# A change to a kernel

A Trainium2 kernel in Tile. Each change is traced through the code before it is run; then its result is given, and at the end why.

## The inputs

From the reference program:

~~~python
D_MODEL = 1024
BATCH = 1
SEQ = 512
DEPTH = 2
GLA_HEADS = 4
GLA_DK = 64
GLA_DV = 128
GLA_GATE_RANK = 16
GLA_GATE_TEMP = 16.0
GLA_CHUNK = 64
NSA_HEADS = 8
NSA_KV_GROUPS = 2
NSA_HPG = NSA_HEADS // NSA_KV_GROUPS
NSA_DH = 64
NSA_CMP_BLOCK = 32
NSA_CMP_STRIDE = 16
NSA_CMP_HIDDEN = 128
NSA_SEL_BLOCK = 64
NSA_TOPN = 16
NSA_WINDOW = 512
NSA_QBLOCK = 128
NSA_BRANCHES = 3
SGU_WIDTH = 2 * D_MODEL
SGU_GROUPS = 8
SGU_CHUNK = 128
FFN_HIDDEN = 4 * D_MODEL
NORM_EPS = 1e-6
NEG_BIG = -1e30
POS_BIG = 1e30
EVEN_PROJ_SIZES = (GLA_HEADS * GLA_DK, GLA_HEADS * GLA_DK, GLA_HEADS * GLA_DV, GLA_GATE_RANK, GLA_HEADS * GLA_DV, NSA_HEADS * NSA_DH, NSA_KV_GROUPS * NSA_DH, NSA_KV_GROUPS * NSA_DH, NSA_KV_GROUPS * NSA_DH, NSA_KV_GROUPS * NSA_DH, NSA_KV_GROUPS * NSA_DH, NSA_KV_GROUPS * NSA_DH, NSA_HEADS * NSA_BRANCHES)
EVEN_PROJ_WIDTH = sum(EVEN_PROJ_SIZES)
EVEN_MIX_WIDTH = GLA_HEADS * GLA_DV + NSA_HEADS * NSA_DH
DEPTH_2 = 1
HEAD_DIM = 64
N_HEADS_B = 4
def setup_inputs(seed=0):
    out = dict(first_inputs(seed))
    for name, value in second_inputs(seed + 1).items():
        if name != "x":
            out[name + "_2"] = value
    return out
def setup_inputs(seed=0):
    import zlib
    import numpy as np
    out = dict(_drawn_inputs(seed))
    spreads = {}
    factors = {'nsa_gate_b': 4.701,
     'o_ln_g': 3.8,
     'o_ln_b': 8.0,
     'b_ada_2': 6.216,
     'norm_mix_2': 8.0,
     'norm_ffn_2': 8.0,
     'norm_final_2': 2.781}
    for name, (base, spread) in spreads.items():
        noise = np.random.default_rng([zlib.crc32(name.encode()), seed]).standard_normal(out[name].shape)
        drawn = base * np.exp(spread * noise) if base else spread * noise
        out[name] = jnp.asarray(drawn.astype(out[name].dtype))
    for name, factor in factors.items():
        out[name] = (out[name] * factor).astype(out[name].dtype)
    return out
~~~

## The kernel

This version passes the check below. Parts that the changes do not touch are left out, as marked.

~~~python
from contextlib import ExitStack, nullcontext
import numpy as np
import concourse.bacc as _bacc
import concourse.bass as bass
import concourse.tile as tile
from concourse import mybir
from concourse.bass_utils import run_bass_kernel_spmd
F32 = mybir.dt.float32
F32R = mybir.dt.float32r
BF = mybir.dt.bfloat16
U32 = mybir.dt.uint32
AF = mybir.ActivationFunctionType
ALU = mybir.AluOpType
AX = mybir.AxisListType
PSUM = bass.MemoryType.PSUM
P = 128
T = 512
NT = 4
# ... lines 19 to 22 left out
E_GQ, E_GK, E_GV, E_GLR, E_GR, E_NQ = 0, 256, 512, 1024, 1040, 1552
E_KC, E_VC, E_KS, E_VS, E_KW, E_VW, E_NG = 2064, 2192, 2320, 2448, 2576, 2704, 2832
# ... lines 25 to 30 left out
def plan():
    u = []
    def fm(tag, name, layer, cols, k0=0, kc=KD):
        u.append((tag, name, layer, k0, kc, np.asarray(cols)))
# ... lines 35 to 44 left out
    tm = np.concatenate([_r(E_VS), _r(E_VW), _r(E_NG, 24), _r(E_GLR, 16)])
    for k0, kc in ((0, 3), (3, 3), (6, 2)):
# ... lines 47 to 137 left out
WMAX = 1024
HALVES = ((0, 256), (256, 512))
def build_consts():
    i = np.arange(P)
    q, k = i[:, None], i[None, :]
    parts = {}
# ... lines 144 to 159 left out
    for name, a in parts.items():
        a = np.asarray(a, np.float32).reshape(P, -1)
        off[name] = (n, a.shape[1])
        cols.append(a)
# ... lines 164 to 170 left out
VEC_SIZES.update(ln_g=16, ln_b=16, nmix=8, nffn=8, nfin=8, b_ada=48, bf=4,
                 gn=4, ngb=24, posk=16, posv=16, w2k=128, w2v=64)
VEC_OFF = {}
_n = 0
for _k, _v in VEC_SIZES.items():
# ... lines 176 to 182 stand in the diff
    def norm(a0, b0, a1, b1, d0, e0, c1, d1, e1):
        return (((a0, 0), (b0, 0), (99, 0)), ((a1, 1), (b1, 1), (d0, 0), (e0, 0), (c1, 1)), ((d1, 1), (e1, 1)))
    k0, k1 = (tuple((k, i) for k in range(KD)) for i in range(2))
# ... lines 186 to 194 left out
class Kernel:
# ... lines 196 to 199 left out
        self.pbufs = {}
# ... lines 201 to 206 left out
    def unit(self, tag):
        nc = self.nc
        t, _, _, _, kc, cols = self.plan[self.pos]
# ... lines 210 to 212 left out
        raw, hi, lo = (self.turned(r).tile([P, WMAX], dt, tag="w", name=f"w{r}{self.pos}")
# ... lines 214 to 222 left out
    def split(self, hi, lo, src):
        self.nc.scalar.copy(hi, src)
        self.nc.vector.tensor_tensor(lo, src, hi.bitcast(F32), ALU.subtract)
    def mm3(self, out, s, m, start, stop):
        mm = self.nc.tensor.matmul
        mm(out, s[0], m[0], start=start, stop=False)
        mm(out, s[0], m[1], start=False, stop=False)
        self.gemm = mm(out, s[1], m[0], start=False, stop=stop).ins
    def bank(self, ps, name, tag=None):
        if tag is None:
            self.turn = (self.turn + 1) % 2
            tag = "go"[self.turn] if self.wide else "g"
        return ps.tile([P, T], F32, tag=tag, name=f"{name}{self.pos}", bufs=self.pbufs[tag])
    def fm_unit(self, w, x, ps):
        kc, n = w[0].shape[1], w[0].shape[2]
# ... lines 238 to 243 left out
    def fm(self, tag, x):
        return next(self.fm_unit(self.unit(tag), x, self.ps))
    def head(self, tag, x, tm=False, more=()):
        ps = self.ps
        ws, extra = [], []
        outs = [self.bank(ps, f"h{j}_", "go"[j % 2]) for j in range(4)]
        outs += [self.bank(ps, f"h{j}_", "s") for j in range(4, 4 + len(more))]
        def step(i):
            t0, t1 = HALVES[i]
            n = KD if more else KD - 2 * i
            order = [(k, j) for k in range(n) for j in range(4)]
            order += [(k, j) for j in range(4) for k in range(n, KD)]
            for k, j in order:
                while len(ws) < 4:
                    ws.append(self.unit(tag))
                w = [ws[k // 2][e][:, k % 2] for e in range(2)]
                if not tm:
                    self.mm3(outs[j][:, t0:t1], tuple(w[e][:, j * P:(j + 1) * P] for e in range(2)),
                             (x[0][:, k, t0:t1], x[1][:, k, t0:t1]), k == 0, k == KD - 1)
                    yield 1
                elif j < 2:
                    c = 2 * i + j
                    self.mm3(outs[c], tuple(x[e][:, k, c * P:(c + 1) * P] for e in range(2)), w, k == 0, k == KD - 1)
                    yield 2
            for j, t in enumerate(more):
                if i == 0:
                    extra.append(self.unit(t))
                for k in range(KD):
                    self.mm3(outs[4 + j][:, t0:t1], tuple(w[:, k] for w in extra[j]), (x[0][:, k, t0:t1], x[1][:, k, t0:t1]),
                             k == 0, k == KD - 1)
                    yield 1
        return outs, step
    def tail(self, parts, evac):
        first = min(p[2] for p in parts)
        def step(i):
# ... lines 279 to 306 left out
        for at, part in sorted(events, key=lambda e: e[0]):
# ... lines 308 to 312 left out
    def tm(self, tag, x, ksplit, n, cls=False, pairs=((0, 1), (2, 3))):
        ws = [self.unit(tag) for _ in ksplit]
        for pair in pairs:
            outs = {i: self.bank(self.ps, f"t{i}_") for i in pair}
            k = 0
            for w, kc in zip(ws, ksplit):
                for kk in range(kc):
                    for i in pair:
                        if cls:
                            s = tuple(x[j][:, k].rearrange("p (l r) -> p r l", r=4)[:, i] for j in range(2))
                        else:
                            s = tuple(x[j][:, k, i * P:(i + 1) * P] for j in range(2))
                        self.mm3(outs[i][:, :n], s, (w[0][:, kk], w[1][:, kk]), k == 0, k == KD - 1)
                    k += 1
            for i in pair:
                yield i, outs[i]
    def stat_add(self, ss, src, j, last=KD - 1):
# ... lines 330 to 336 left out
        if j < last:
            nc.gpsimd.tensor_tensor(ss["acc"], ss["acc"], sq, ALU.add)
            return
        with self.tc.high_priority(URGENT):
            nc.vector.tensor_tensor(ss["acc"], ss["acc"], sq, ALU.add)
    def stat_sum(self, ss):
# ... lines 343 to 351 stand in the diff
        nc = self.nc
        n = out.shape[1]
        t = self.small.tile([P, NT], F32, tag="ph", name="ph", bufs=3)
        nc.vector.tensor_scalar(t[:, :n], src, mul, add, ALU.mult, ALU.add)
        nc.gpsimd.tensor_tensor(out, t[:, :n], self.mhalf[:, :n], ALU.pow)
    def col_to_bc(self, o, cols):
        for i in range(cols.shape[1]):
            self.mark = self.nc.tensor.matmul(o[:, i * P:(i + 1) * P], cols[:, i:i + 1].to_broadcast([P, P]), self.ident,
                                              start=True, stop=True).ins
    def rstd(self, ss):
        col = self.small.tile([P, 2], F32, tag="rcol", name="rcol", bufs=4)
        with self.tc.high_priority(URGENT):
            self.pow_half(col, ss["ps"], 1.0 / D, EPS)
# ... lines 365 to 369 left out
    def vec(self, name, i=None):
        o, n = VEC_OFF[name]
        if i is not None:
            o, n = o + i, 1
        return self.vecs[:, o:o + n] if o < NVEC else self.vecs0[:, o - NVEC:o - NVEC + n]
    def cst(self, name):
        o, n = self.coff[name]
        if o < NCONST:
            return self.consts[:, o:o + n]
        return self.consts0[:, o - NCONST:o - NCONST + n]
    def region(self, pool, dt=F32R):
        return pool.tile([P, KD, T], dt, tag="a", name=f"a{self.pos}")
    def pair(self, pool):
        return self.region(pool), self.region(pool)
# ... lines 384 to 387 left out
    def bridge(self, m, gname, ss, s2, x, nxt, rb, col, i):
# ... lines 389 to 392 left out
        _, b = self.rstd(ss)
# ... lines 394 to 397 left out
                t = self.tmp.tile([P, 256], F32, tag="pn", name="pn")
# ... lines 399 to 412 left out
    def shifted(self, x, b, g, sh, i):
        nc = self.nc
        t0, t1 = HALVES[i]
        for k in range(KD):
            yield
            s = self.mod[:, sh * 8 + k:sh * 8 + k + 1]
            t = self.tmp.tile([P, 256], F32, tag="pn", name="mi")
            nc.vector.scalar_tensor_tensor(t, self.h[:, k, t0:t1], g[:, k:k + 1], b, ALU.mult, ALU.mult)
            nc.scalar.activation(x[0][:, k, t0:t1], t, AF.Identity, bias=s)
            nc.vector.scalar_tensor_tensor(x[1][:, k, t0:t1], t, s, x[0][:, k, t0:t1].bitcast(F32), ALU.add, ALU.subtract)
    def boundary(self, tail, bridge, head, where):
        for _ in tail(0):
            pass
        b = [bridge(i) for i in range(2)]
        for step, events in zip((tail(1), head(0), head(1)), where):
            self.woven(step, [(at, b[i]) for at, i in events])
    def run(self):
        tc, nc, a = self.tc, self.nc, self.a
# ... lines 431 to 439 stand in the diff
            self.tmp = pool("tmp", 2)
            self.rings = {r: [pool("w" + r, n)] * n for r, n in RINGS[0]}
            self.A = pool("A", 2)
# ... lines 443 to 447 left out
            self.ident = self.cst("ident")
            self.ones = cp.tile([P, P], F32, name="ones")
            nc.vector.memset(self.ones, 1.0)
            self.mhalf = cp.tile([P, NT], F32, name="mhalf")
            nc.vector.memset(self.mhalf, -0.5)
            self.identb = cp.tile([P, P], BF, name="identb")
# ... lines 454 to 459 stand in the diff
            self.hp = pool("hp", reuse_waits="tile")
            self.mp = pool("mp", reuse_waits="tile")
            self.B = pool("B", 2, reuse_waits="tile")
            self.h = self.hp.tile([P, KD, T], F32, name="h")
            nc.scalar.dma_start(self.h, a["xT"])
            m = self.region(self.mp, F32)
            ss = self.stats()
            def evac0(j, i, o):
                t0, t1 = HALVES[i]
                nc.scalar.copy(m[:, j, t0:t1], o)
                self.stat_add(ss[i], o, j)
            o = self.fm("eo", cat)
            for i, (t0, t1) in enumerate(HALVES):
                evac0(0, i, o[:, t0:t1])
            tail = self.tail([([self.unit("eo") for _ in range(7)], cat, 1)], evac0)
# ... lines 475 to 477 left out
            tail, ss = self.mixer2(tail, m, post, ss)
            self.swiglu(tail, ss)
            assert self.pos == len(self.plan)
# ... lines 481 to 486 stand in the diff
            x = self.pair(self.A)
            self.consts0 = nb.tile([P, a["consts"].shape[1] - NCONST], F32, name="consts0")
            self.vecs0 = nb.tile([P, a["vecs"].shape[1] - NVEC], F32, name="vecs0")
            qs = nb.tile([P, 2, 4, T], F32R, name="qs")
            khh = [[nb.tile([P, T], F32R, name=f"khh{i}{g}") for g in range(2)] for i in range(2)]
            klo = [[nb.tile([P, T], F32R, name=f"klo{i}{g}") for g in range(2)] for i in range(2)]
            ntm = nb.tile([P, NT, 40], F32, name="ntm")
            vhl = nb.tile([P, NT, 4, P], F32R, name="vhl")
            hid = [nb.tile([P, 2, 32], F32, name=f"hidg{i}") for i in range(2)]
            kc = [nb.tile([P, 64], F32R, name=f"kc{i}") for i in range(2)]
            vcmp = [nb.tile([P, 2, 4, 64], F32R, name=f"vcmp{e}") for e in range(2)]
            zero = nb.tile([P, 32], F32, name="zero")
            nc.gpsimd.memset(zero, 0.0)
# ... lines 500 to 506 stand in the diff
                    if k < 2:
                        first.append(self.unit(("kc", "vc")[k]))
                nc.sync.dma_start(self.consts, a["consts"][:, :NCONST])
# ... lines 510 to 512 left out
                for k in range(KD):
                    self.scaled(x, xin[:, k], k, self.vec("ng00", k), 0, T)
                    for i, (t0, t1) in enumerate(HALVES):
# ... lines 516 to 522 stand in the diff
                for i, (t0, t1) in enumerate(HALVES):
                    self.stat_sum(ss[i])
                    c, b = self.rstd(ss[i])
                    nc.vector.tensor_copy(col[:, 2 * i:2 * i + 2], c)
                    nc.scalar.copy(rb[:, t0:t1], b)
                stk = []
                for i, o in enumerate(outs):
                    t = cb.tile([P, T], F32, name=f"cT{i}")
                    nc.vector.tensor_mul(t, o, rb)
# ... lines 532 to 535 left out
                    stk.append(s)
                def compressed(i):
                    blk = cb.tile([P, 16, 2, 31], F32, name=f"blk{i}")
                    pos = self.vec("posk" if i == 0 else "posv")
                    v = stk[i].rearrange("p g (n s) -> p s g n", s=16)
                    for half in range(2):
                        for g in range(2):
# ... lines 543 to 549 stand in the diff
                    nc.gpsimd.memset(hid[i], 0.0)
                    self.gelu(hid[i][:, :, 0:31], hp[:, :62], cb)
                for i in range(6):
                    if i >= 4:
                        compressed(i - 4)
# ... lines 555 to 557 left out
                    for g in range(2):
                        u, v = (slice(e * 64, e * 64 + 64) for e in (g, 1 - g))
                        t = cb.tile([P, T], F32, tag="qt", name="qt", bufs=3)
                        if i < 4:
                            nc.vector.scalar_tensor_tensor(t[u], o[u], 0.125, rb[u], ALU.mult, ALU.mult)
                        else:
                            nc.vector.tensor_mul(t[u], o[u], rb[u])
                        nc.scalar.dma_start(t[v], t[u])
                        hi = qs[:, g, i] if i < 4 else khh[i - 4][g]
                        nc.scalar.copy(hi, t)
                        if i < 4:
                            nc.vector.tensor_tensor(qs[v, g, i], t[v], hi[v].bitcast(F32), ALU.subtract)
                        else:
                            nc.vector.tensor_tensor(klo[i - 4][g], t, hi.bitcast(F32), ALU.subtract)
                for i, o in self.tm("ntm", x, (3, 3, 2), 296):
                    t = cb.tile([P, 256], F32, tag="qt", name="vt", bufs=3)
                    nc.scalar.activation(t, o[:, :256], AF.Copy, scale=col[:, i:i + 1])
# ... lines 575 to 581 stand in the diff
                    nc.scalar.copy(kc[g][:, :32], o[:, g * 32:g * 32 + 32])
                    u, v = (slice(e * 64, e * 64 + 64) for e in (g, 1 - g))
                    nc.vector.tensor_tensor(kc[g][u, 32:], o[u, g * 32:g * 32 + 32], kc[g][u, :32].bitcast(F32), ALU.subtract)
# ... lines 585 to 591 stand in the diff
                                         start=True, stop=True)
                for i in range(4):
                    r = slice(32 * i, 32 * i + 32)
                    self.split(vcmp[0][r, :, i], vcmp[1][r, :, i], o[r, :128].rearrange("p (g d) -> p g d", g=2))
            wk = ctx.enter_context(tc.tile_pool(name="nwk", bufs=3, reuse_waits="tile"))
# ... lines 597 to 613 stand in the diff
        t = pool.tile([P, 62], F32, tag="ge", name="ge", bufs=2)
        nc.scalar.activation(t, z, AF.Square)
        nc.vector.tensor_scalar(t, t, 0.044715, 1.0, ALU.mult, ALU.add)
        nc.vector.tensor_mul(t, t, z)
        nc.scalar.activation(t, t, AF.Exp, scale=-2.0 * float(np.sqrt(2.0 / np.pi)))
        nc.vector.tensor_scalar_add(t, t, 1.0)
        nc.vector.reciprocal(t, t)
        nc.vector.tensor_tensor(out, t.rearrange("p (g n) -> p g n", g=2), z.rearrange("p (g n) -> p g n", g=2), ALU.mult)
    def scores(self, s, q, hh, lo, stop):
        mm = self.nc.tensor.matmul
        mm(s, q, hh, start=True, stop=False)
        mm(s, q, lo, start=False, stop=stop)
    def nsa_attention(self, qs, khh, klo, ntm, vhl, kc, vcmp, nb, wk, ob):
        nc = self.nc
        st = nb
        gt = nb.tile([P, NT, 24], F32, name="gates")
        nc.vector.tensor_tensor(gt, ntm[:, :, 0:24], self.vec("ngb").unsqueeze(1).to_broadcast([P, NT, 24]), ALU.add)
        nc.scalar.activation(gt, gt, AF.Exp, scale=-1.0)
        nc.vector.tensor_scalar_add(gt, gt, 1.0)
# ... lines 633 to 716 stand in the diff
                    lo = (h % 2) * 64
                    t = ob[lo:lo + 64, h // 2]
# ... lines 719 to 724 stand in the diff
        for kb in range(nk):
            nc.tensor.transpose(pt[:, kb * P:(kb + 1) * P], p[:, kb * P:(kb + 1) * P], self.ident)
        n = nk * P
        if eng % 2 == 0:
            nc.scalar.copy(pts[:, :n], pt[:, :n])
        else:
            nc.vector.tensor_copy(pts[:, :n], pt[:, :n])
        for kb in range(nk):
            nc.tensor.matmul(o, pts[:, kb * P:(kb + 1) * P], v(kb), start=kb == 0, stop=kb == nk - 1)
    def log_sigmoid(self, out, z, wk, n):
        nc = self.nc
        t = wk.tile([P, n], F32, tag="b" if n == T else "a", name="ls1", bufs=2 if n == T else 1)
        u = wk.tile([P, n], F32, tag="b", name="ls2", bufs=2 if n == T else 1)
        nc.vector.tensor_scalar(u, z, 0.0, None, ALU.min)
        nc.vector.scalar_tensor_tensor(t, u, 2.0, z, ALU.mult, ALU.subtract)
        nc.scalar.activation(t, t, AF.Exp)
        nc.scalar.activation(t, t, AF.Ln, bias=self.ones[:, 0:1])
        nc.vector.tensor_tensor(out, u, t, ALU.subtract)
    def gla(self, x, col, rb, ntm, gb, wk):
        nc, a = self.nc, self.a
        gk = gb.tile([P, 2, T], F32, name="gk")
        gq = gb.tile([P, 4, T], F32, name="gq")
        nc.gpsimd.memset(gq, 0.0)
        wg = gb.tile([17, 256], F32, name="wg")
        nc.gpsimd.dma_start(wg, a["wgate"])
        rs = gb.tile([P, NT, T], F32, tag="gv", name="reset")[:, 0]
        nc.gpsimd.memset(rs, 1.0)
        nc.gpsimd.memset(rs.rearrange("p (n s) -> p n s", s=64)[:, :, 0:1], 0.0)
        at = gb.tile([P, NT, P], F32, name="at")
        nc.gpsimd.memset(at, 0.0)
# ... lines 755 to 790 stand in the diff
            t = wk.tile([P, T], F32, tag="b", name="e1")
            nc.vector.tensor_tensor(t.rearrange("p (n s) -> p n s", s=64), last.to_broadcast([P, 8, 64]), b3, ALU.subtract)
            nc.scalar.activation(t, t, AF.Exp, scale=1.0 / 16.0)
            nc.vector.tensor_mul(t, t, gk[:, i])
            o = self.bank(self.ps, "ktp", "g")
            for c in range(NT):
                nc.tensor.transpose(o[:, c * P:(c + 1) * P], t[:, c * P:(c + 1) * P], self.ident)
            nc.vector.tensor_copy(ktok[:, :, i], o.rearrange("p (c d) -> p c d", c=NT))
            t = wk.tile([P, T], F32, tag="b", name="e2")
            nc.scalar.activation(t, b[:, i], AF.Exp, scale=1.0 / 16.0)
            for e in range(2):
                r = slice(e * 64, e * 64 + 64)
                nc.vector.tensor_mul(gq[r, 2 * i + e], gq[r, 2 * i + e], t[r])
# ... lines 804 to 865 stand in the diff
            wk = ctx.enter_context(tc.tile_pool(name=f"fw{l}", bufs=3, reuse_waits="tile"))
            if l == 0:
                self.ada = ctx.enter_context(tc.tile_pool(name="ada", bufs=2, reuse_waits="tile"))
            x = self.pair(self.B)
            rb = self.rb_tile()
            outs, head = self.head("w1", x, more=("w1",) * 2)
            s2 = self.stats(ss)
            self.boundary(tail, lambda i: self.bridge(m, post, ss[i], s2, x, f"ng{l}2", rb, None, i), head, PLACES[f"ffn{l}"])
            m = self.region(self.mp, F32)
            def w1():
                y = self.region(self.A)
# ... lines 877 to 908 left out
        for _ in range(units):
# ... lines 910 to 915 left out
    def modulation(self, step):
# ... lines 917 to 926 left out
        lo, hi = (48 * (step + i - 1) // 7 for i in range(2))
# ... lines 928 to 932 left out
    def sgu(self, tail, m, post, ss):
        tc, nc, a = self.tc, self.nc, self.a
        with ExitStack() as ctx:
            vp = ctx.enter_context(tc.tile_pool(name="vp", bufs=1, reuse_waits="tile"))
            wk = ctx.enter_context(tc.tile_pool(name="gw", bufs=2, reuse_waits="tile"))
            x = self.pair(self.B)
            rb = self.rb_tile()
            col = vp.tile([P, NT], F32, name="colg")
            outs, head = self.head("sv", x, tm=True)
# ... lines 942 to 950 left out
            stats = vp.tile([P, NT, 4, 6], F32, name="bst")
# ... lines 952 to 957 left out
            rs = vp.tile([P, NT], F32, name="rs")
# ... lines 959 to 1013 left out
    def mixer2(self, tail, m, post, ss):
        tc, nc, a = self.tc, self.nc, self.a
        slopes = [2.0 ** (-8.0 * h / 12.0) for h in range(1, 13)]
        with ExitStack() as ctx:
            vp = ctx.enter_context(tc.tile_pool(name="v2", bufs=1, reuse_waits="tile"))
            wk = ctx.enter_context(tc.tile_pool(name="wk2", bufs=2, reuse_waits="tile"))
            st = ctx.enter_context(tc.tile_pool(name="st2", bufs=4, reuse_waits="tile"))
# ... lines 1021 to 1031 left out
            outs, head = self.head("kq", x, more=("ka",) * 2)
# ... lines 1033 to 1048 left out
            def kq(k, q):
                r = self.region(self.A)
                ks, qs = [], []
# ... lines 1052 to 1062 left out
            def scores(s, q, k, lo, i0, n, k0, stop=True):
                r = slice(lo, lo + 64)
                q = tuple(t[r, i0:i0 + P] for t in q)
                k = tuple(t[r, k0:k0 + n] for t in k)
                mm = nc.tensor.matmul
                mm(s, q[0], k[0], start=True, stop=False)
                mm(s, q[0], k[1], start=False, stop=False)
                mm(s, q[1], k[0], start=False, stop=stop)
# ... lines 1071 to 1109 left out
            pairs = {}
# ... lines 1111 to 1118 left out
            SM = [None] + [vp.tile([P, 4, 4], F32, name=f"SM{g}") for g in (1, 2)]
# ... lines 1120 to 1122 left out
            def classes():
                for g in (1, 2):
                    dist = self.cst(f"dist{g}")
                    for hh in range(4):
                        h = 4 * g + hh
                        lo = (h % 2) * 64
# ... lines 1129 to 1138 left out
                        for r in range(4):
                            nc.scalar.activation(p[:, r * P:(r + 1) * P], L[:, r], AF.Exp, bias=MX[g][:, r, hh:hh + 1],
                                                 accum_out=SM[g][:, r, hh:hh + 1])
                        pts = wk.tile([P, T], F32, tag="pts", name="pts12")
# ... lines 1143 to 1151 left out
            def natural():
                dist = self.cst("dist0")
                for i in range(NT):
# ... lines 1155 to 1157 left out
                    ks, qs = pairs["a"]
# ... lines 1159 to 1161 left out
                    for h in range(4):
# ... lines 1163 to 1167 left out
                        nc.scalar.activation(p[:, :n], L[:, :n], AF.Exp, bias=nat[:, i, 256 + h:257 + h],
                                             accum_out=nat[:, i, 260 + h:261 + h])
# ... lines 1170 to 1174 left out
            def merge():
# ... lines 1176 to 1210 left out
                for c in range(2):
# ... lines 1212 to 1215 left out
                    lo = ya[1][:, c].rearrange("p (l r) -> p r l", r=4)
# ... lines 1217 to 1220 left out
            def forgetting():
                for h in range(4):
                    lo = (h % 2) * 64
                    if h % 2 == 0:
                        ob = vp.tile([P, NT, 264], F32, tag="nat", name="ob2")[:, :, :P]
# ... lines 1226 to 1230 left out
                    sums = st.tile([P, NT], F32, tag="sums", name="sumsf")
# ... lines 1232 to 1243 left out
                        mx = st.tile([P, 1], F32, tag="mx", name="mxf")
# ... lines 1245 to 1287 left out
        ss = self.stats()
# ... lines 1289 to 1298 left out
    def swiglu(self, tail, ss):
        tc, nc = self.tc, self.nc
        with ExitStack() as ctx:
            wk = ctx.enter_context(tc.tile_pool(name="w3", bufs=3, reuse_waits="tile"))
# ... lines 1303 to 1361 left out
    for _, name, layer, k0, kc, cols in plan():
        w = i[name][layer][k0 * P:(k0 + kc) * P]
        c0, n = int(cols[0]), len(cols)
# ... lines 1365 to 1406 left out
~~~

## The check

Each version is built for the chip and then run in the instruction-level simulator with its race detector on. The run must end, and the outputs must be finite and agree with the reference within bounds. A version can fail by a data race, a semaphore race, a deadlock, NaN or inf, wrong values, a read of memory that it has not written, or a refusal by the build. The simulator fills memory that was never written with NaN and refuses most reads of bytes that still belong to an earlier tile. Tile gives a tile its slot at its first write; tiles of one tag take their slots in the order in which the code first writes them, while other ready work may be reordered; a deadlock over slots is found when the kernel is built.

## Change 1, to the kernel above

~~~diff
--- before.py
+++ after.py
@@ -176,7 +176,8 @@
     VEC_OFF[_k] = (_n, _v)
     _n += _v
 NVEC = VEC_OFF["gn"][0]
-SEQUENCE = "gnnnnn" + "gn" * 13 + "0gn1gn2gn3"
+SEQUENCE = ("Acgc AcgTc AgTCgP ATgP AgTgP AgTgP ATgP ATgP AgTPg ATgP0 A0TgP0 AT1P1 ATgP12 AT2P2 ATgP03 A1T3Ps2 sT3P s3Ps"
+            .replace(" ", ""))
 RINGS = (("raw", 3), ("hi", 4), ("lo", 4)), (("hi", 3), ("lo", 3))
 URGENT = 300
 def bridge_places():
@@ -343,9 +344,9 @@
         for i in range(2):
             self.mark = self.nc.tensor.matmul(ss["ps"][:, i:i + 1], ss["acc"][:, i * P:(i + 1) * P], self.ones[:, 0:1],
                                               start=True, stop=True).ins
-    def stats(self, ss=None):
+    def stats(self, ss=None, tags="ss"):
         if ss is None:
-            n = [self.bank(self.ps, f"n{i}_", "s") for i in range(2)]
+            n = [self.bank(self.ps, f"n{i}_", tags[i]) for i in range(2)]
             return [{"n": t, "ps": t[:, 256:258], "tag": ""} for t in n]
         return [{"n": s["n"], "ps": s["n"][:, 258:260], "tag": "b"} for s in ss]
     def pow_half(self, out, src, mul, add):
@@ -431,9 +432,6 @@
         with ExitStack() as ctx:
             def pool(name, bufs=1, **kw):
                 return ctx.enter_context(tc.tile_pool(name=name, bufs=bufs, **kw))
-            self.ps = pool("ps", 2, space=PSUM)
-            for tag, n in (("g", 2), ("o", 2), ("s", 4)):
-                self.pbufs[tag] = n
             cp = pool("const")
             self.small = pool("small", 2)
             self.rbp = pool("rbp", 1)
@@ -454,6 +452,8 @@
             self.causb = cp.tile([P, P], BF, name="causb")
             self.mod = cp.tile([P, 48], F32, name="mod")
             cat = self.layer0_mix()
+            self.ps = pool("ps", 2, space=PSUM, reuse_waits="tile")
+            self.pbufs = {"g": 2, "o": 2, "s": 4}
             self.wide = True
             for r, n in RINGS[1]:
                 self.rings[r] = self.rings[r] + [pool(f"w{r}2", n, reuse_waits="tile")] * n
@@ -481,6 +481,8 @@
     def layer0_mix(self):
         tc, nc, a = self.tc, self.nc, self.a
         with ExitStack() as ctx:
+            self.ps = ctx.enter_context(tc.tile_pool(name="ps0", bufs=1, space=PSUM))
+            self.pbufs = {"g": 2, "o": 1, "a": 1, "b": 1, "x": 1, "y": 1, "c": 1}
             nb = ctx.enter_context(tc.tile_pool(name="nsa", bufs=1))
             col = nb.tile([P, NT], F32, name="col0")
             rb = self.rb_tile()
@@ -500,7 +502,7 @@
             with ExitStack() as cctx:
                 cb = cctx.enter_context(tc.tile_pool(name="cmp", bufs=1))
                 xin = cb.tile([P, KD, T], F32, name="xin")
-                ss = self.stats()
+                ss = self.stats(tags="xy")
                 first = []
                 for k, n in ((0, 1), (1, 1), (2, 2), (4, 2), (6, 2)):
                     nc.sync.dma_start(xin[:, k:k + n], a["xT"][:, k:k + n])
@@ -516,7 +518,7 @@
                         self.stat_add(ss[i], xin[:, k, t0:t1], k)
                 nc.vector.tensor_copy(self.identb, self.ident)
                 nc.vector.tensor_copy(self.causb, self.cst("causneg"))
-                outs = [self.bank(self.ps, f"kvc{i}", "o") for i in range(2)]
+                outs = [self.bank(self.ps, f"kvc{i}", "ab"[i]) for i in range(2)]
                 for k in range(KD):
                     for w, o in zip(first, outs):
                         self.mm3(o, (w[0][:, k], w[1][:, k]), (x[0][:, k], x[1][:, k]), k == 0, k == KD - 1)
@@ -543,7 +545,7 @@
                             nc.vector.tensor_tensor(
                                 blk[:, 8 * half:8 * half + 8, g], v[:, 0:16:2, g, half:half + 31],
                                 pos[:, 8 * half:8 * half + 8].unsqueeze(2).to_broadcast([P, 8, 31]), ALU.add)
-                    hp = self.bank(self.ps, "hid", "s")
+                    hp = self.bank(self.ps, "hid", "xy"[i])
                     for l in range(16):
                         nc.tensor.matmul(hp[:, :62], w1[i][:, l], blk[:, l].rearrange("p g n -> p (g n)"),
                                          start=l == 0, stop=l == 15)
@@ -575,7 +577,7 @@
                     nc.scalar.activation(ntm[:, i], o[:, 256:296], AF.Copy, scale=col[:, i:i + 1])
                     t = t.rearrange("p (b d) -> p b d", b=4)
                     self.split(vhl[:, i, :, 0:64], vhl[:, i, :, 64:128], t)
-                o = self.bank(self.ps, "kcp", "s")
+                o = self.bank(self.ps, "kcp", "x")
                 for g in range(2):
                     nc.tensor.matmul(o[:, g * 32:g * 32 + 32], self.vec("w2k"), hid[0][:, g], start=True, stop=True)
                 for g in range(2):
@@ -585,7 +587,7 @@
                     nc.vector.tensor_copy(kc[g][v, 32:], zero[v])
                 for e in range(2):
                     nc.gpsimd.memset(vcmp[e].bitcast(F32), 0.0)
-                o = self.bank(self.ps, "vcp", "s")
+                o = self.bank(self.ps, "vcp", "y")
                 for g in range(2):
                     for i in range(4):
                         nc.tensor.matmul(o[32 * i:32 * i + 32, g * 64:(g + 1) * 64], hid[1][:, g], self.vec("w2v"),
@@ -597,17 +599,19 @@
             ob = wk.tile([P, 4, T], F32, name="ob", bufs=1)
             gb = ctx.enter_context(tc.tile_pool(name="gla", bufs=1, reuse_waits="tile"))
             gw = ctx.enter_context(tc.tile_pool(name="glw", bufs=2, reuse_waits="tile"))
-            gla = self.gla(x, col, rb, ntm, gb, gw)
-            nsa = self.nsa_attention(qs, khh, klo, ntm, vhl, kc, vcmp, nb, wk, ob)
-            cat = None
+            gla, heads = self.gla(x, col, rb, ntm, gb, gw)
+            parts = dict(zip("cCATP", self.nsa_attention(qs, khh, klo, ntm, vhl, kc, vcmp, nb, wk, ob)))
+            parts["g"] = gla
+            parts.update(zip("0123", heads))
+            def pairs():
+                for c in range(4):
+                    self.split(self.cat[0][:, 4 + c], self.cat[1][:, 4 + c], ob[:, c])
+                    yield
+            parts["s"] = pairs()
+            self.cat = None
             for step in SEQUENCE:
-                if step == "g":
-                    cat = next(gla)
-                elif step == "n":
-                    next(nsa)
-                else:
-                    c = int(step)
-                    self.split(cat[0][:, 4 + c], cat[1][:, 4 + c], ob[:, c])
+                next(parts[step])
+            cat = self.cat
         return cat
     def gelu(self, out, z, pool):
         nc = self.nc
@@ -633,84 +637,104 @@
         nc.vector.reciprocal(gt, gt)
         g3 = gt.rearrange("p t (h b) -> p t h b", b=3)
         pcs = []
-        for i in range(NT):
-            p = wk.tile([P, 8, 32], F32, tag="p", name="pc", bufs=5)
-            pcs.append(p.rearrange("p h c -> p (h c)"))
-            neg = self.cst("cneg").rearrange("p (t c) -> p t c", t=NT)[:, i]
-            msk = self.cst("cmask").rearrange("p (t c) -> p t c", t=NT)[:, i]
+        def compressed():
+            for i in range(NT):
+                p = wk.tile([P, (2 + i // 2) * P], F32, tag=f"p{1 + i // 2}", name="pc", bufs=2)
+                p = p[:, :256].rearrange("p (h c) -> p h c", h=8)
+                pcs.append(p.rearrange("p h c -> p (h c)"))
+                neg = self.cst("cneg").rearrange("p (t c) -> p t c", t=NT)[:, i]
+                msk = self.cst("cmask").rearrange("p (t c) -> p t c", t=NT)[:, i]
+                for g in range(2):
+                    s = self.bank(self.ps, "sc", "g")
+                    for j in range(4):
+                        nc.tensor.matmul(s[:, j * 64:(j + 1) * 64], qs[:, g, j, i * P:(i + 1) * P], kc[g], start=True, stop=True)
+                    sp = s[:, :256].rearrange("p (h e c) -> p h e c", h=4, e=2)
+                    pg = p[:, 4 * g:4 * g + 4]
+                    nc.vector.tensor_tensor(pg, sp[:, :, 0], neg.unsqueeze(1).to_broadcast([P, 4, 32]), ALU.add)
+                    nc.vector.tensor_tensor(pg, pg, sp[:, :, 1], ALU.add)
+                mx = st.tile([P, 8], F32, tag="cmx", name="cmx", bufs=2)
+                nc.vector.tensor_reduce(mx, p, AX.X, ALU.max)
+                nc.gpsimd.tensor_tensor(p, p, mx.unsqueeze(2).to_broadcast([P, 8, 32]), ALU.subtract)
+                nc.scalar.activation(p, p, AF.Exp)
+                if i == 0:
+                    nc.vector.tensor_tensor(p, p, msk.unsqueeze(1).to_broadcast([P, 8, 32]), ALU.mult)
+                sm = st.tile([P, 8], F32, tag="csm", name="csm", bufs=2)
+                nc.vector.tensor_reduce(sm, p, AX.X, ALU.add)
+                nc.vector.tensor_scalar_max(sm, sm, 1e-30)
+                nc.vector.reciprocal(sm, sm)
+                nc.vector.tensor_tensor(sm, sm, g3[:, i, :, 0], ALU.mult)
+                nc.gpsimd.tensor_tensor(p, p, sm.unsqueeze(2).to_broadcast([P, 8, 32]), ALU.mult)
+                yield
+        def split_parts():
+            return tuple(wk.tile([P, T], F32R, tag=t, name=t, bufs=4) for t in ("pth", "ptl"))
+        def compressed_values():
             for g in range(2):
-                s = self.bank(self.ps, "sc", "s")
-                for j in range(4):
-                    nc.tensor.matmul(s[:, j * 64:(j + 1) * 64], qs[:, g, j, i * P:(i + 1) * P], kc[g], start=True, stop=True)
-                sp = s[:, :256].rearrange("p (h e c) -> p h e c", h=4, e=2)
-                pg = p[:, 4 * g:4 * g + 4]
-                nc.vector.tensor_tensor(pg, sp[:, :, 0], neg.unsqueeze(1).to_broadcast([P, 4, 32]), ALU.add)
-                nc.vector.tensor_tensor(pg, pg, sp[:, :, 1], ALU.add)
-            mx = st.tile([P, 8], F32, tag="cmx", name="cmx", bufs=2)
-            nc.vector.tensor_reduce(mx, p, AX.X, ALU.max)
-            nc.vector.tensor_tensor(p, p, mx.unsqueeze(2).to_broadcast([P, 8, 32]), ALU.subtract)
-            nc.scalar.activation(p, p, AF.Exp)
-            nc.vector.tensor_tensor(p, p, msk.unsqueeze(1).to_broadcast([P, 8, 32]), ALU.mult)
-            sm = st.tile([P, 8], F32, tag="csm", name="csm", bufs=2)
-            nc.vector.tensor_reduce(sm, p, AX.X, ALU.add)
-            nc.vector.tensor_scalar_max(sm, sm, 1e-30)
-            nc.vector.reciprocal(sm, sm)
-            nc.vector.tensor_tensor(sm, sm, g3[:, i, :, 0], ALU.mult)
-            nc.vector.tensor_tensor(p, p, sm.unsqueeze(2).to_broadcast([P, 8, 32]), ALU.mult)
+                pt = self.bank(self.ps, "ptc", "g")
+                for i in range(NT):
+                    nc.tensor.transpose(pt[:, i * P:(i + 1) * P], pcs[i][:, g * P:(g + 1) * P], self.ident)
+                ph, pl = split_parts()
+                self.split(ph, pl, pt)
+                v = [t[:, g].rearrange("p h d -> p (h d)") for t in vcmp]
+                for e in range(2):
+                    o = self.bank(self.ps, "oc", "g")
+                    self.mm3(o, tuple(t[:, e * P:(e + 1) * P] for t in v), (ph, pl), True, True)
+                    nc.scalar.copy(ob[:, 2 * g + e], o)
             yield
-        for g in range(2):
-            pt = self.bank(self.ps, "ptc", "s")
-            for i in range(NT):
-                nc.tensor.transpose(pt[:, i * P:(i + 1) * P], pcs[i][:, g * P:(g + 1) * P], self.ident)
-            ph, pl = (wk.tile([P, T], F32R, tag=t, name=t, bufs=4) for t in ("pth", "ptl"))
-            self.split(ph, pl, pt)
-            v = [t[:, g].rearrange("p h d -> p (h d)") for t in vcmp]
-            for e in range(2):
-                o = self.bank(self.ps, "oc", "o")
-                self.mm3(o, tuple(t[:, e * P:(e + 1) * P] for t in v), (ph, pl), True, True)
-                nc.scalar.copy(ob[:, 2 * g + e], o)
-        yield
+        halves = self.bank(self.ps, "halves", "c").rearrange("p (e n) -> p e n", e=2)
+        todo = [(h, b) for h in range(8) for b in range(2)]
+        probs, parts = {}, {}
+        def score_steps():
+            for h, b in todo:
+                g, j = h // 4, h % 4
+                ss = self.bank(self.ps, "sn3_", "a"), self.bank(self.ps, "sn2_", "b")
+                ss = {3: ss[0], 2: ss[1][:, :384], 1: halves[:, 0], 0: ss[1][:, 384:]}
+                for i in (3, 2, 1, 0):
+                    n = (i + 1) * P
+                    self.scores(ss[i], qs[:, g, j, i * P:(i + 1) * P], khh[b][g][:, :n], klo[b][g][:, :n], False)
+                for i in (3, 2, 1, 0):
+                    nc.tensor.matmul(ss[i][:, i * P:(i + 1) * P], self.identb, self.causb, start=False, stop=True)
+                rs = st.tile([P, NT], F32, tag="sums", name="sums", bufs=3)
+                ps = {}
+                for i in (3, 2, 1, 0):
+                    n = (i + 1) * P
+                    mx = st.tile([P, 1], F32, tag="mx", name="mx", bufs=4)
+                    nc.vector.tensor_reduce(mx, ss[i], AX.X, ALU.max, negate=True)
+                    ps[i] = wk.tile([P, n], F32, tag=f"p{i}", name="pn", bufs=2)
+                    nc.scalar.activation(ps[i], ss[i], AF.Exp, bias=mx, accum_out=rs[:, i:i + 1])
+                    if i % 2 == 0:
+                        r = rs[:, i:i + 2]
+                        nc.vector.reciprocal(r, r)
+                        for k in (i + 1, i):
+                            nc.gpsimd.tensor_scalar(ps[k], ps[k], rs[:, k:k + 1], g3[:, k, h, 1 + b:2 + b], ALU.mult, ALU.mult)
+                probs[h, b] = ps
+                yield
         place = ((0, 0), (1, 0), (2, 0), (1, 384))
-        for h in range(8):
-            g, j = h // 4, h % 4
-            o = self.bank(self.ps, "on", "o")
-            for b in range(2):
-                ps = []
-                rs = st.tile([P, NT], F32, tag="sums", name="sums", bufs=3)
-                for i in range(NT):
-                    n = (i + 1) * P
-                    s = self.bank(self.ps, "sn", "s")
-                    self.scores(s[:, :n], qs[:, g, j, i * P:(i + 1) * P], khh[b][g][:, :n], klo[b][g][:, :n], False)
-                    nc.tensor.matmul(s[:, n - P:n], self.identb, self.causb, start=False, stop=True)
-                    mx = st.tile([P, 1], F32, tag="mx", name="mx", bufs=4)
-                    nc.vector.tensor_reduce(mx, s[:, :n], AX.X, ALU.max, negate=True)
-                    p = wk.tile([P, T], F32, tag="p", name="pn", bufs=5)
-                    nc.scalar.activation(p[:, :n], s[:, :n], AF.Exp, bias=mx, accum_out=rs[:, i:i + 1])
-                    ps.append(p)
-                    if i % 2:
-                        r = rs[:, i - 1:i + 1]
-                        nc.vector.reciprocal(r, r)
-                        for k in (i - 1, i):
-                            n = (k + 1) * P
-                            nc.gpsimd.tensor_scalar(ps[k][:, :n], ps[k][:, :n], rs[:, k:k + 1], g3[:, k, h, 1 + b:2 + b],
-                                                    ALU.mult, ALU.mult)
-                pts = [self.bank(self.ps, f"pt{e}_", "s") for e in range(3)]
-                parts = []
+        def transpose_steps():
+            for k in todo:
+                ps = probs.pop(k)
+                parts[k] = []
                 for e, kbs in enumerate(((0,), (1, 3), (2,))):
+                    n = 256 if e == 2 else T
+                    pt = self.bank(self.ps, f"pt{e}_", "xy"[e]) if e < 2 else halves[:, 1]
                     for kb in kbs:
                         c0 = place[kb][1]
                         for i in range(kb, NT):
                             c = c0 + (i - kb) * P
-                            nc.tensor.transpose(pts[e][:, c:c + P], ps[i][:, kb * P:(kb + 1) * P], self.ident)
-                    n = 256 if e == 2 else T
-                    ph, pl = (wk.tile([P, T], F32R, tag=t, name=t, bufs=4) for t in ("pth", "ptl"))
-                    self.split(ph[:, :n], pl[:, :n], pts[e][:, :n])
-                    parts.append((ph, pl))
+                            nc.tensor.transpose(pt[:, c:c + P], ps[i][:, kb * P:(kb + 1) * P], self.ident)
+                    ph, pl = split_parts()
+                    self.split(ph[:, :n], pl[:, :n], pt)
+                    parts[k].append((ph, pl))
+                yield
+        def value_steps():
+            for h, b in todo:
+                ptp = parts.pop((h, b))
+                if b == 0:
+                    o = self.bank(self.ps, "on", "o")
                 for kb in range(NT):
                     e, c0 = place[kb]
                     n = T - kb * P
                     for q in range(2):
-                        nc.tensor.matmul(o[:, kb * P:], vhl[:, kb, 2 * b + g], parts[e][q][:, c0:c0 + n],
+                        nc.tensor.matmul(o[:, kb * P:], vhl[:, kb, 2 * b + h // 4], ptp[e][q][:, c0:c0 + n],
                                          start=b == 0 and kb == 0 and q == 0, stop=b == 1 and q == 1,
                                          skip_group_check=True)
                 if b:
@@ -719,6 +743,7 @@
                     for half in range(2):
                         nc.vector.tensor_tensor(t, t, o[half * 64:half * 64 + 64], ALU.add)
                 yield
+        return compressed(), compressed_values(), score_steps(), transpose_steps(), value_steps()
     def pv(self, o, p, nk, wk, v, eng, pt):
         nc = self.nc
         pts = wk.tile([P, T], F32, tag="pts", name="pts")
@@ -755,36 +780,29 @@
         S = gb.tile([P, 2, 8, P], F32, name="S")
         for i in range(2):
             nc.gpsimd.memset(S[:, i, 0], 0.0)
-        glrT = wk.tile([P, T], F32, tag="a", name="glrT", bufs=1)[:17]
-        nc.vector.memset(glrT, 1.0)
-        o = self.bank(self.ps, "glrp", "g")
-        for i in range(NT):
-            nc.tensor.transpose(o[:16, i * P:(i + 1) * P], ntm[:, i, 24:40], self.ident)
-        nc.vector.tensor_copy(glrT[:16], o[:16])
         bk = gb.tile([P, 4, T], F32, tag="bk", name="bk")
         b, ktok = bk[:, 0:2], bk[:, 2:4].rearrange("p i (c d) -> p c i d", c=NT)
         decay = gb.tile([P, 2, 8], F32, name="decay")
-        for i in range(2):
-            o = self.bank(self.ps, "zg", "o")
-            nc.tensor.matmul(o, wg[:, i * P:(i + 1) * P], glrT, start=True, stop=True)
-            self.log_sigmoid(b[:, i], o, wk, T)
-            nc.vector.tensor_tensor_scan(b[:, i], rs, b[:, i], 0.0, ALU.mult, ALU.add)
-        yield
-        for i in range(2):
-            nc.vector.tensor_mul(gk[:, i], self.fm("gk", x), rb)
-        yield
-        for i in range(2):
+        gv = []
+        gr = []
+        def queries(i):
             o = self.fm("gq", x)
             for e in range(2):
                 r = slice(e * 64, e * 64 + 64)
                 nc.vector.scalar_tensor_tensor(gq[r, 2 * i + e], o[r], 0.125, rb[r], ALU.mult, ALU.mult)
-        yield
-        gv = gb.tile([P, NT, T], F32, tag="gv", name="gv")
-        for i, o in self.tm("gv", x, (2, 2, 2, 2), 512):
-            nc.scalar.activation(gv[:, i], o, AF.Copy, scale=col[:, i:i + 1])
-            if i % 2:
-                yield
-        for i in range(2):
+        def decays():
+            glrT = wk.tile([P, T], F32, tag="a", name="glrT", bufs=1)[:17]
+            nc.vector.memset(glrT, 1.0)
+            o = self.bank(self.ps, "glrp", "g")
+            for i in range(NT):
+                nc.tensor.transpose(o[:16, i * P:(i + 1) * P], ntm[:, i, 24:40], self.ident)
+            nc.vector.tensor_copy(glrT[:16], o[:16])
+            for i in range(2):
+                o = self.bank(self.ps, "zg", "g")
+                nc.tensor.matmul(o, wg[:, i * P:(i + 1) * P], glrT, start=True, stop=True)
+                self.log_sigmoid(b[:, i], o, wk, T)
+                nc.vector.tensor_tensor_scan(b[:, i], rs, b[:, i], 0.0, ALU.mult, ALU.add)
+        def decayed(i):
             b3 = b[:, i].rearrange("p (n s) -> p n s", s=64)
             last = b3[:, :, 63:64]
             nc.scalar.activation(decay[:, i], last.rearrange("p n o -> p (n o)"), AF.Exp, scale=1.0 / 16.0)
@@ -804,62 +822,88 @@
             t = wk.tile([P, T], F32, tag="b", name="e3")
             nc.scalar.activation(t, b[:, i], AF.Exp, scale=-1.0 / 16.0)
             nc.vector.tensor_mul(gk[:, i], gk[:, i], t)
-            yield
-        for i in range(2):
-            ds = [self.bank(self.ps, "ds", "s") for e in range(2)]
+        def states(i):
+            ds = [self.bank(self.ps, "ds", "g") for e in range(2)]
             for n in range(7):
                 c, half = n // 2, (n % 2) * 64
                 for j in range(2):
                     nc.tensor.matmul(ds[n % 2][j * 64:(j + 1) * 64, c * P:(c + 1) * P],
                                      ktok[half:half + 64, c, i, j * 64:(j + 1) * 64],
-                                     gv[half:half + 64, c, (2 * i + j) * P:(2 * i + j + 1) * P], start=True, stop=True)
+                                     gv[0][half:half + 64, c, (2 * i + j) * P:(2 * i + j + 1) * P], start=True, stop=True)
             for n in range(7):
                 c = n // 2
                 nc.vector.scalar_tensor_tensor(S[:, i, n + 1], S[:, i, n], decay[:, i, n:n + 1],
                                                ds[n % 2][:, c * P:(c + 1) * P], ALU.mult, ALU.add)
+        def steps():
+            for i in range(2):
+                nc.vector.tensor_mul(gk[:, i], self.fm("gk", x), rb)
+                yield
+            decays()
             yield
-        gr = gb.tile([P, 4, T], F32, tag="bk", name="gr")
-        for i in range(4):
-            o = self.fm("gr", x)
-            nc.vector.tensor_mul(gr[:, i], o, rb)
-            t = wk.tile([P, T], F32, tag="a", name="sig", bufs=1)
-            nc.scalar.activation(t, gr[:, i], AF.Exp, scale=-1.0)
-            nc.scalar.activation(t, t, AF.Ln, bias=self.ones[:, 0:1])
-            nc.scalar.activation(t, t, AF.Exp, scale=-1.0)
-            nc.vector.tensor_mul(gr[:, i], gr[:, i], t)
+            queries(0)
             yield
+            queries(1)
+            yield
+            gv.append(gb.tile([P, NT, T], F32, tag="gv", name="gv"))
+            tm = self.tm("gv", x, (2, 2, 2, 2), 512, pairs=((0,), (1,), (2,), (3,)))
+            for n in range(NT):
+                if n < 2:
+                    decayed(n)
+                    yield
+                i, o = next(tm)
+                nc.scalar.activation(gv[0][:, i], o, AF.Copy, scale=col[:, i:i + 1])
+                yield
+            for i in range(2):
+                states(i)
+                yield
+            gr.append(gb.tile([P, 4, T], F32, tag="bk", name="gr"))
+            for i in range(4):
+                o = self.fm("gr", x)
+                g = gr[0][:, i]
+                nc.vector.tensor_mul(g, o, rb)
+                t = wk.tile([P, T], F32, tag="a", name="sig", bufs=1)
+                nc.scalar.activation(t, g, AF.Exp, scale=-1.0)
+                nc.scalar.activation(t, t, AF.Ln, bias=self.ones[:, 0:1])
+                nc.scalar.activation(t, t, AF.Exp, scale=-1.0)
+                nc.vector.tensor_mul(g, g, t)
+                yield
         gm = self.cst("gmask").bitcast(U32).unsqueeze(1).to_broadcast([P, NT, P])
-        cat = self.pair(self.A)
-        for h in range(4):
+        def head(h):
             i = h // 2
+            g = gr[0][:, h]
             o = self.bank(self.ps, "atp", "g")
             for c in range(NT):
                 nc.tensor.matmul(o[:, c * P:(c + 1) * P], gk[:, i, c * P:(c + 1) * P],
                                  gq[:, h, c * P:(c + 1) * P], start=True, stop=True)
-            A = at
-            nc.vector.copy_predicated(A, gm, o.rearrange("p (c t) -> p c t", c=NT))
+            nc.vector.copy_predicated(at, gm, o.rearrange("p (c t) -> p c t", c=NT))
+            yield
             o = self.bank(self.ps, "gop", "g")
             for c in range(NT):
-                nc.tensor.matmul(o[:, c * P:(c + 1) * P], gv[:, c, h * P:(h + 1) * P], A[:, c], start=True, stop=False)
+                nc.tensor.matmul(o[:, c * P:(c + 1) * P], gv[0][:, c, h * P:(h + 1) * P], at[:, c], start=True, stop=False)
                 for e in range(2):
                     n = 2 * c + e
                     nc.tensor.matmul(o[:, n * 64:(n + 1) * 64], S[:, i, n], gq[:, h, n * 64:(n + 1) * 64],
                                      start=False, stop=e == 1)
-            nc.vector.scalar_tensor_tensor(gr[:, h], gr[:, h], self.vec("gn", h), o, ALU.mult, ALU.mult)
+            nc.vector.scalar_tensor_tensor(g, g, self.vec("gn", h), o, ALU.mult, ALU.mult)
             sq = wk.tile([P, T], F32, tag="a", name="gsq", bufs=1)
             nc.scalar.activation(sq, o, AF.Square)
+            yield
             gs = self.bank(self.ps, "gsum", "g")
             for c in range(NT):
                 nc.tensor.matmul(gs[:, c:c + 1], sq[:, c * P:(c + 1) * P], self.ones[:, 0:1],
                                  start=True, stop=True)
-            rc = self.small.tile([P, NT], F32, tag="rcol4", name="grc", bufs=1)
+            rc = self.small.tile([P, NT], F32, tag="rcol4", name="grc", bufs=4)
             self.pow_half(rc, gs[:, :4], 1.0 / 128.0, EPS)
+            yield
             o = self.bank(self.ps, "cbg", "g")
             self.col_to_bc(o, rc)
             t = wk.tile([P, T], F32, tag="b", name="goh")
-            nc.vector.tensor_mul(t, gr[:, h], o)
-            self.split(cat[0][:, h], cat[1][:, h], t)
-            yield cat
+            nc.vector.tensor_mul(t, g, o)
+            if self.cat is None:
+                self.cat = self.pair(self.A)
+            self.split(self.cat[0][:, h], self.cat[1][:, h], t)
+            yield
+        return steps(), [head(h) for h in range(4)]
     def ffn(self, l, tail, m, post, ss):
         tc, nc = self.tc, self.nc
         with ExitStack() as ctx:
~~~

### Trace

1. The hunks in the diff's order:
   - `SEQUENCE` becomes a string over c C A T P g 0-3 s.
   - `stats` takes `tags`.
   - The PSUM pool splits: `ps0` has g2, o, a, b, x, y, c; `ps` is reopened later with g2, o2, s4.
   - Banks kvc, hid, kcp and vcp move to a/b and x/y.
   - The driver uses a dict of generators, `pairs()` and `self.cat`.
   - Attention is cut into five generators. Tags `p0`..`p3` have two slots each, and `pc` tiles share `p1` and `p2`. `halves` sits on bank c.
   - GLA is cut into `steps()` and four `head(h)`; `rcol4` gets four slots.

2. Trip counts. Is any `next` one too many? The groups hold A 16, T 16, P 16, c 4, C 1, s 4, and 4 of each digit. For g: 1+1+2+1+2+2+1+1+2+1+1+1+1 = 17. `steps()` yields 2 (gk) + 1 + 2 + 6 (two decayed, four gv) + 2 + 4 = 17. `todo` has 16 entries. All counts match.

3. Order of data. `gr` is appended at g number 14, in `ATgP0`, before head 0 starts. Heads 1, 2 and 3 start after g 15, 16 and 17. The shared `at` runs 0.1, 0.2, 1.1, 1.2, 2.1, 2.2, 3.1, 3.2, so no head overwrites another's copy. `self.cat` is made by the fourth 0 in `ATgP03`, before the first s. The last s (c=3) follows P number 16. C writes `ob` in the third group, before any `tensor_tensor(t, t, o...)`, which needs b=1 and so P number 2. These close.

4. PSUM count: 2+1+1+1+1+1+1 = 8 banks, and the layer-0 pool is released before `ps` opens. It fits.

5. Tag `a` in `glw` has one slot. In `A0TgP0`, 0.2 writes `gsq`, g writes `sig`, and 0.3 reads `gsq`. Does `sig` block? It waits for the `gs` matmul, which comes later in code. That matmul needs `gsq` and a `g` bank, taken after `gr`'s product bank and free of `sig`. It can be scheduled first, so this closes.

6. Slots of `p1`, two of them. First writes follow code order: the first groups are A1 c1 g c2 | A2 c3 g T1 c4 | A3 g T2 C g P1. `pc` uses `tag=f"p{1 + i // 2}"`, so pc0 and pc1 are on `p1`, pc2 and pc3 on `p2`. The `p1` order is A1.p1, pc0, pc1, A2.p1, A3.p1. A1.p1 and pc0 take the two slots. pc1 waits for A1.p1, freed by T1's transposes with kb 0 and 1. A2.p1 then waits for pc0 or pc1, both held in `pcs` until C: `nc.tensor.transpose(pt..., pcs[i][:, g * P:(g + 1) * P], self.ident)`.

7. Can C release pc0 early? Its last reader is the g=1 transpose, in a second `ptc` on tag `g`. The order there is ptc, oc, oc, ptc. The first oc needs `ph` from the whole of the first ptc, hence transposes of pc0 to pc3. So pc0 and pc1 are freed only after pc2 and pc3 exist.

8. Slots of `p2`: the order is A1.p2, A2.p2, pc2, pc3. A1 and A2 take both slots. pc2 waits for A1.p2's last reader, and pc3 for the next free slot, which is A2.p2's, since pc2 itself lives to C.
   - A2.p2's readers are T2's transposes with i=2, kb 0, 1, 2.
   - In T2 the first write of `pt0_` is i=0, then i=1. ps[1] is A2.p1. ps[0] needs `nc.vector.reciprocal(r, r)` over `rs[:, 0:2]`, whose column 1 is `accum_out` of the exp that writes A2.p1.
   - So the preceding writes of that bank need A2.p1, which needs C, which needs pc3, which needs T2.

9. Could the scheduler run the i=2 transposes first and break the loop? Tile gives two TensorE instructions on one bank queue order, so i=2 stays behind i=0 and i=1. A second path does not rest on that. `halves` is one tile in one bank: `1: halves[:, 0]` holds scores, `halves[:, 1]` receives kb=2. Tile's dependencies are by bank across engines. T1's kb=2 write follows A2's exp reading `halves[:, 0]`, and that exp writes A2.p1, which waits for C. C needs pc2, pc2 needs A1.p2, and A1.p2 is freed only after T1's kb=2 transpose. This is a second cycle, closed already at T1.

10. PSUM bits, for the case of no cycle. `2: ss[1][:, :384]` and `0: ss[1][:, 384:]` share bank b. The first loop runs `self.scores(ss[i]...)` for 3, 2, 1, 0, so the `start=True` for i=0 comes after both score matmuls of i=2. The Trainium skill's PSUM page says such a start clears the bits of the whole 2 KiB bank on the written quadrants. The later `matmul(ss[i][:, i * P:(i + 1) * P], self.identb, self.causb, start=False...)` for i=2 then finds clear bits in columns 256 to 383 and overwrites the diagonal scores with the mask alone. On a chip that is finite and wrong on every head, since the i=2 softmax sees zeros there. The same hazard reaches `halves[:, 0]`: a transpose on `halves[:, 1]` between scores and mask would clear bits too.

11. Remaining places. GpSimd gets only SBUF operands: `p`, `mx`, `sm`, `ps[k]`, `rs`, `g3`. Dropping the `msk` product for i>0 rests on constants that are left out: rows from 128 on see at least one compressed key, so `neg` alone suffices if it carries the mask. The uninitialised third of a `p2` pc tile is never read, since `p[:, :256]` cuts it off. SBUF: five 2 KiB `p` slots (10 KiB) become 2·(0.5+1+1.5+2) = 10 KiB, no growth.

12. Ranking. The slot cycle between `p1`, `p2`, T1/T2 and C is met when the kernel is built, before any value is computed. On a chip the overwritten diagonal in bank b would otherwise give wrong values on every schedule. The forecast is a deadlock over slots, with the fault in bank b as the fallback if Tile tracked bank c and the transposes more finely.

Verdict before the run: it deadlocks (chance of passing: 5 in 100).

### Result

The version deadlocked.

~~~text
DeadlockException: Deadlock detected!
Tile whi16_1428 (needed by I-1431, InstTensorCopy from kernel.py::219) is waiting for a slot of tag 'w' of pool 'whi' (bufs=4); all of that tag's slots are held by whi12_988, whi13_1196, whi14_1299, whi15_1422.
Tile sn3_14_1237 (needed by I-1239, InstMatmult from kernel.py::628) is waiting for a slot of tag 'a' of pool 'ps0' (bufs=1); all of that tag's slots are held by sn3_13_1068.
Tile wraw19_1966 (needed by I-1969, InstDMACopy from kernel.py::218) is waiting for a slot of tag 'w' of pool 'wraw' (bufs=3); all of that tag's slots are held by wraw16_1427, wraw17_1433, wraw18_1439.
Tile pn_953 (needed by I-954, InstActivation from kernel.py::703) is waiting for a slot of tag 'p1' of pool 'nwk' (bufs=2); all of that tag's slots are held by pc_842, pc_900.
Tile g0_13_993 (needed by I-994, InstMatmult from kernel.py::229) is waiting for a slot of tag 'g' of pool 'ps0' (bufs=2); all of that tag's slots are held by sc12_963, sc12_970.
Tile pc_962 (needed by I-968, InstTensorTensor from kernel.py::653) is waiting for a slot of tag 'p2' of pool 'nwk' (bufs=2); all of that tag's slots are held by pn_826, pn_946.
Tile sn2_14_1238 (needed by I-1241, InstMatmult from kernel.py::628) is waiting for a slot of tag 'b' of pool 'ps0' (bufs=1); all of that tag's slots are held by sn2_13_1069.
Tile pn_1085 (needed by I-1086, InstActivation from kernel.py::703) is waiting for a slot of tag 'p3' of pool 'nwk' (bufs=2); all of that tag's slots are held by pn_822, pn_942.
If the tiles on a line above must be live at the same time, raise bufs= for their tag or give some of them another tag.
  line 1447, in kernel: nc = build({k: v.shape for k, v in arr.items()})
  line 1441, in build: with tile.TileContext(nc) as tc:
~~~

## Trying a fix

Steps 6 to 8: `pn_953` waits behind `pc_842` and `pc_900`, `pc_962` behind `pn_826` and `pn_946`. One repair is to let `C` free every `pc` without a `pn`; reordering adds no SBUF. Step 10's bank-b masks are mended too, by masking before the next start.

~~~diff
--- before.py
+++ after.py
@@ -177,5 +177,5 @@
     _n += _v
 NVEC = VEC_OFF["gn"][0]
-SEQUENCE = ("Acgc AcgTc AgTCgP ATgP AgTgP AgTgP ATgP ATgP AgTPg ATgP0 A0TgP0 AT1P1 ATgP12 AT2P2 ATgP03 A1T3Ps2 sT3P s3Ps"
+SEQUENCE = ("cgc cgc AgC AT AgTP ATgP AgTgP AgTgP ATgP ATgP AgTPg ATgP0 A0TgP0 AT1P1 ATgP12 AT2P2 ATgP03 A1T3Ps2 sT3P s3Ps"
             .replace(" ", ""))
 RINGS = (("raw", 3), ("hi", 4), ("lo", 4)), (("hi", 3), ("lo", 3))
@@ -692,5 +692,4 @@
                     n = (i + 1) * P
                     self.scores(ss[i], qs[:, g, j, i * P:(i + 1) * P], khh[b][g][:, :n], klo[b][g][:, :n], False)
-                for i in (3, 2, 1, 0):
                     nc.tensor.matmul(ss[i][:, i * P:(i + 1) * P], self.identb, self.causb, start=False, stop=True)
                 rs = st.tile([P, NT], F32, tag="sums", name="sums", bufs=3)
~~~

The four `pc` tiles fill `p1` and `p2` before any `pn`, and `C` needs no `pn`, so it frees them for the first score steps. T1 then precedes A3, which needs its slots. The counts stay c 4, C 1, A, T and P 16, g 17. Each mask now meets set bits. The remaining risk is a later cycle over `pth`, bank c or tag `g`, or a fault in left-out lines; none was found by hand. Chance of passing: 79 in 100.

The patched version passed the check.

The run confirms that the patched version builds and passes; it was not run on a chip. The patch cures the slot cycle for the check. It gives up the start of the score steps among the compressed ones: the first `A` now follows all four `c`, and its `p2` and `p1` tiles wait for `C`. A separate tag for `pc` is another place, at 4 KiB a partition; it was not run. No run tested the mask hunk alone, so its need is not proven.

## Why change 1 failed

Tiles on one tag take slots in the code order of their first writes. A holder closes a cycle when its last reader cannot run until a tile that waits for that slot has been written. A last reader that merely stands later in the code does not, as step 5 shows. Here the second score step's `p1` tile waits for a slot held by the first two `pc` tiles until `C`, and `C` needs the third `pc` tile. That tile waits for the first score step's `p2` tile, whose last transpose, into `halves[:, 1]`, waits for the second score step's exp on `halves[:, 0]`, and that exp writes the `p1` tile. Before the change the four `pc` tiles and the `C` transposes stood ahead of every `pn` on one five-slot tag, and each score tile had its own bank; there was no `halves`.

On a chip. The build stops while the instructions are being ordered, so no program exists and nothing reaches a chip.

The trace in hindsight. The forecast was right. Step 9's path through `halves` decided it, "closed already at T1", and the holders are the tiles that steps 6 and 8 predict. Step 8's other loop, through T2 and the fourth compressed tile, would come later. Step 10's cleared bits were a second fault that no run tested alone: the patched version puts each mask right after its scores, so the i=2 mask comes before the i=0 start in bank b. Step 10's closing remark does not apply to the change: in its code no transpose stands between the scores and the mask on `halves`. Step 11 rests on left-out constants for `msk`.

To carry over. When long-lived tiles are put on a tag that rotating tiles use, list first writes and last readers in code order, and include the waits that come from two uses of one PSUM bank.
